# A change to a kernel

A Trainium2 kernel in raw Bass for eight cores. Each change is traced through the code before it is run; then its result is given, and at the end why.

## The inputs

From the reference program:

~~~python
D_MODEL = 2048
BATCH = 8
SEQ = 2048
DEPTH = 4
CHUNK = 64
QBLK = 128
EPS = 1e-6
A_HEADS = 8
A_NOPE = 128
A_ROPE = 64
A_VDIM = 128
A_QLORA = 512
A_KVLORA = 256
ROPE_THETA = 10000.0
B_HEADS = 8
B_HDIM = 128
B_PREV = 8
B_BAND = (B_PREV + 1) * CHUNK
REL_CLIP = 128
SG_WIDTH = D_MODEL
SG_GROUPS = 8
SG_LEN = 128
A_WIDTH = A_HEADS * A_VDIM
B_WIDTH = B_HEADS * B_HDIM
AB_WIDTH = A_WIDTH + B_WIDTH
AB_IN = A_QLORA + A_KVLORA + A_ROPE + 3 * B_WIDTH + AB_WIDTH
N_EVEN = (DEPTH + 1) // 2
N_ODD = DEPTH // 2
kernel_name = "hybrid_mla_bandattn_gmlp_sandwich_adaln"
def setup_inputs(seed: int = 0) -> dict:
    key = jax.random.key(seed)
    ks = jax.random.split(key, 20)
    f32 = jnp.float32
    nrm = lambda k, shp, s: jax.random.normal(k, shp, f32) * s
    return {
        "x": nrm(ks[0], (BATCH, SEQ, D_MODEL), 1.0),
        "c": nrm(ks[1], (BATCH, D_MODEL), 1.0),
        "w_mod": nrm(ks[2], (DEPTH, D_MODEL, 3 * D_MODEL), 0.5 * D_MODEL ** -0.5),
        "b_mod": nrm(ks[3], (DEPTH, 3 * D_MODEL), 0.01),
        "g_pre": 1.0 + nrm(ks[4], (DEPTH, D_MODEL), 0.05),
        "g_post": 1.0 + nrm(ks[5], (DEPTH, D_MODEL), 0.05),
        "ab_w_in": nrm(ks[6], (N_EVEN, D_MODEL, AB_IN), D_MODEL ** -0.5),
        "a_g_q": 1.0 + nrm(ks[7], (N_EVEN, A_QLORA), 0.05),
        "a_w_uq": nrm(ks[8], (N_EVEN, A_QLORA, A_HEADS * (A_NOPE + A_ROPE)), A_QLORA ** -0.5),
        "a_g_kv": 1.0 + nrm(ks[9], (N_EVEN, A_KVLORA), 0.05),
        "a_w_ukv": nrm(ks[10], (N_EVEN, A_KVLORA, A_HEADS * (A_NOPE + A_VDIM)), A_KVLORA ** -0.5),
        "b_rel_bias": nrm(ks[11], (N_EVEN, B_HEADS, 2 * REL_CLIP + 1), 0.5),
        "ab_w_out": nrm(ks[12], (N_EVEN, AB_WIDTH, D_MODEL), AB_WIDTH ** -0.5),
        "sg_w_in": nrm(ks[13], (N_ODD, D_MODEL, 3 * SG_WIDTH), D_MODEL ** -0.5),
        "sg_ln_g": 1.0 + nrm(ks[14], (N_ODD, SG_WIDTH), 0.05),
        "sg_ln_b": nrm(ks[15], (N_ODD, SG_WIDTH), 0.01),
        "sg_w_s": nrm(ks[16], (N_ODD, SG_GROUPS, SG_LEN, SG_LEN), 0.5 * SG_LEN ** -0.5),
        "sg_b_s": 1.0 + nrm(ks[17], (N_ODD, SG_GROUPS, SG_LEN), 0.05),
        "sg_w_out": nrm(ks[18], (N_ODD, SG_WIDTH, D_MODEL), SG_WIDTH ** -0.5),
    }
~~~

## The kernel

This version passes the check below. Parts that the changes do not touch are left out, as marked.

~~~python
import numpy as np
from contextlib import ExitStack
import concourse.bass as bass
import concourse.mybir as mybir
from concourse.bass_utils import run_bass_kernel_spmd
F32 = mybir.dt.float32
BF16 = mybir.dt.bfloat16
AF = mybir.ActivationFunctionType
ALU = mybir.AluOpType
AX = mybir.AxisListType
S = 2048
D = 2048
DEPTH = 4
EPS = 1e-6
NEG = -30000.0
CE = ("pe", "act", "dve", "pool")
class Tok:
    __slots__ = ("name", "w", "r", "closed", "pr", "psum", "at", "hold")
    ALL = []
    def __init__(self, name, psum=False):
        self.name = name
        self.psum = psum
        self.reset()
        Tok.ALL.append(self)
    def reset(self):
        self.w = {}
        self.r = {}
        self.pr = {}
        self.closed = False
        self.at = 0
        self.hold = 0
# ... lines 32 to 35 left out
class Prog:
# ... lines 37 to 76 left out
    def op(self, eng, fn, r=(), w=(), wp=(), sig=True, dma=False, wl=False):
# ... lines 78 to 111 left out
        for t in wp:
            _merge(waits, t.r)
            if not t.closed:
                _merge(waits, t.pr)
        if eng == "pe":
            waits.pop("pe", None)
        elif xs:
# ... lines 119 to 130 left out
            else:
                waits.pop(eng, None)
# ... lines 133 to 142 left out
        else:
            pr, pw, pwp = self.pend[eng]
# ... lines 145 to 159 left out
        self.stream[eng].append((waits, fn, inc))
        if self.hook is not None and not wl and not self.pend["pe"][0]:
            self.hook()
    def emit(self, eng, e):
        seen = {}
        for waits, fn, inc in self.stream[eng]:
            for k, v in waits.items():
                if seen.get(k, 0) >= v:
                    continue
                seen[k] = v
                e.wait_ge(self.semh(k), v)
            if fn is not None:
                ins = fn(e)
                if inc is not None:
# ... lines 174 to 176 left out
def build(depth=DEPTH, stop=None):
    Tok.ALL = []
    nc = bass.Bass("TRN2", target_bir_lowering=False)
    def din(name, shape, dt=F32):
        return nc.dram_tensor(name, list(shape), dt, kind="ExternalInput").ap()
    def dscr(name, shape, dt):
        return nc.dram_tensor(name, list(shape), dt).ap()
    x_in = din("x", [S, D])
    ccol = din("ccol", [128, 16])
    w_mod = din("w_mod", [4, D, 6144])
    b_mod = din("b_mod", [4, 6144])
# ... lines 188 to 196 stand in the diff
    crep = din("crep", [128, 16])
    ab_w_out = din("ab_w_out", [2, D, D])
    sg_w_in = din("sg_w_in", [2, D, 6144])
    lng_col = din("lng_col", [128, 32])
    lnb_col = din("lnb_col", [128, 32])
    sg_w_s = din("sg_w_s", [2, 8, 128, 128])
# ... lines 203 to 209 stand in the diff
    QN = dscr("QN", [8, 128, S], BF16)
    QR = dscr("QR", [4, 128, S], BF16)
    KN = dscr("KN", [8, 128, S], BF16)
    VA = dscr("VA", [S, 1024], BF16)
    BQ = dscr("BQ", [8, 128, S], BF16)
    BK = dscr("BK", [8, 128, S], BF16)
    BV = dscr("BV", [S, 1024], BF16)
    GT = dscr("GT", [S, D], BF16)
    UG = dscr("UG", [16, 128, S], BF16)
    VR = dscr("VR", [S, D], F32)
    es = ExitStack()
    with es:
        def sb(name, shape, dt):
            return es.enter_context(nc.sbuf_tensor(name, list(shape), dt))
        A = sb("A", [128, 16 * 2048], BF16)
        A3 = A[:].rearrange("p (k t) -> p k t", t=2048)
        AR = sb("AR", [128, 142 * 512], BF16)
        WB = [AR[:, 8192 * i:8192 * (i + 1)] for i in range(4)]
        SL = [AR[:, 32768 + 4096 * i:32768 + 4096 * (i + 1)] for i in range(8)]
        HB = [AR[:, 65536 + 2048 * i:65536 + 2048 * (i + 1)] for i in range(2)]
        row = AR[0:1, 69632:70656].bitcast(F32)
        brow = AR[0:1, 70656:71680].bitcast(F32)
        grow = AR[0:1, 71680:72704].bitcast(F32)
        PS = es.enter_context(nc.psum_tensor("PS", [128, 4096], F32))
        identb = sb("identb", [128, 128], BF16)
        onesb = sb("onesb", [128, 128], BF16)
# ... lines 236 to 248 stand in the diff
        H_t = [Tok("H%d" % i) for i in range(16)]
        HB_t = [Tok("HB%d" % i) for i in range(2)]
        PS_t = [Tok("PS%d" % i, psum=True) for i in range(8)]
        c_t = Tok("consts")
        st_t = [Tok("st%d" % i) for i in range(5)]
        row_t = Tok("row")
        brow_t = Tok("brow")
        grow_t = Tok("grow")
        M_t = [Tok("M%d" % i) for i in range(12)]
        X_t = {id(XS[0]): [Tok("XA%d" % i) for i in range(16)], id(XS[1]): [Tok("XB%d" % i) for i in range(16)],
               id(out): [Tok("out%d" % i) for i in range(16)], id(x_in): [Tok("xin%d" % i) for i in range(16)]}
        QN_t = [Tok("QN%d" % i) for i in range(8)]
        QR_t = [Tok("QR%d" % i) for i in range(4)]
        KN_t = [Tok("KN%d" % i) for i in range(8)]
        VA_t = Tok("VA")
        BQ_t = [Tok("BQ%d" % i) for i in range(8)]
        BK_t = [Tok("BK%d" % i) for i in range(8)]
        BV_t = Tok("BV")
        GT_t = [Tok("GT%d" % i) for i in range(4)]
        UG_t = [Tok("UG%d" % i) for i in range(16)]
        VR_t = [Tok("VR%d" % i) for i in range(16)]
        def H(i):
            return SL[i // 2][:, (i % 2) * 2048:(i % 2) * 2048 + 2048]
        def H32(i):
            return H(i).bitcast(F32)
        def Fs(j):
            return SL[j].bitcast(F32)
        def F_t(j):
            return [H_t[2 * j], H_t[2 * j + 1]]
        def bank(b):
            return PS[:, b * 512:(b + 1) * 512]
        def Ag(k, g):
            return A_t[k][4 * g:4 * g + 4]
        def mm(o, lhsT, rhs, start, stop, r, w, sig):
            P.op("pe", lambda e: e.matmul(o, lhsT, rhs, start=start, stop=stop), r=r, w=w, sig=sig)
        def act(o, i, func, r, w=(), wp=(), bias=None, scale=None, accum=None):
            kw = {}
            if bias is not None:
                kw["bias"] = bias
            if scale is not None:
                kw["scale"] = scale
            if accum is not None:
                kw["accum_out"] = accum
            P.op("act", lambda e: e.activation(out=o, in_=i, func=func, **kw), r=r, w=w, wp=wp)
        def ts(eng, o, i, s1, s2, op0, op1, r, w=(), wp=()):
            if s2 is None:
                P.op(eng, lambda e: e.tensor_scalar(o, i, s1, None, op0), r=r, w=w, wp=wp)
            else:
                P.op(eng, lambda e: e.tensor_scalar(o, i, s1, s2, op0, op1), r=r, w=w, wp=wp)
        def stt(eng, o, i0, sc, i1, op0, op1, r, w=(), wp=()):
            P.op(eng, lambda e: e.scalar_tensor_tensor(o, i0, sc, i1, op0, op1), r=r, w=w, wp=wp)
        def tt(eng, o, i0, i1, op, r, w=(), wp=()):
            P.op(eng, lambda e: e.tensor_tensor(o, i0, i1, op), r=r, w=w, wp=wp)
        def cp(eng, o, i, r, w=(), wp=()):
            P.op(eng, lambda e: e.tensor_copy(o, i), r=r, w=w, wp=wp)
        def recip(o, i, r, w=(), wp=()):
            P.op("dve", lambda e: e.reciprocal(o, i), r=r, w=w, wp=wp)
        def mset(eng, o, val, w=(), wp=()):
            P.op(eng, lambda e: e.memset(o, val), w=w, wp=wp)
        def dma(q, o, i, r=(), w=(), wp=(), slow=False):
            if slow:
                P.op(q, lambda e: e.dma_start(out=o, in_=i, allow_slow_non_contiguous=True), r=r, w=w, wp=wp, dma=True)
            else:
                P.op(q, lambda e: e.dma_start(out=o, in_=i), r=r, w=w, wp=wp, dma=True)
        def chk(name):
            if stop == name:
                raise _Stop()
        rr = {"bank": 0, "fm": 0, "w": 0, "st": 0, "b6": 0, "mod": 0}
        def nb():
            b = rr["bank"] % 8
            rr["bank"] += 1
            return b
        def nfm():
            b = 4 * (rr["fm"] % 2)
            rr["fm"] += 1
            return b
        plan = {"bufs": [], "fns": [], "ready": [], "k": 0, "issued": 0}
        WBUF = {"W%d" % i: (WB[i], [WB_t[i]]) for i in range(4)}
# ... lines 327 to 335 left out
        def wload_generic(buf, issue_fn):
            k = plan["k"]
            plan["k"] += 1
            if P.hook is None:
                plan["fns"].append(issue_fn)
                plan["ready"].append(max(t.at for t in WBUF[buf][1]))
                issue_fn()
            elif plan["issued"] <= k:
                wpump(k)
        def ring():
            rr["w"] += 1
            return "W%d" % ((rr["w"] - 1) % 4)
        def wload(src, nkc, ncols, bufcols=None, col_off=0, buf=None):
            bufcols = bufcols or ncols
            buf = buf or ring()
            ap, toks = WBUF[buf]
            view = ap[:, 0:nkc * bufcols].rearrange("p (k c) -> p k c", c=bufcols)
            def issue():
                P.op("pool", lambda e: e.dma_start(out=view[:, :, col_off:col_off + ncols], in_=src.rearrange("(k p) c -> p k c", p=128)),
                     w=toks, dma=True, wl=True)
            wload_generic(buf, issue)
            return view, toks
        def consts():
            dma("pool", identb[:], ident_d[:, :], w=[c_t])
# ... lines 360 to 371 stand in the diff
                return
            l, cg = mod_seq[n]
            c0 = (cg % 4) * 512
            dma("sp", brow, b_mod[l:l + 1, cg * 512:(cg + 1) * 512], w=[brow_t])
            if cg // 4 == 1:
                dma("sp", grow, g_pre[l:l + 1, c0:c0 + 512], w=[grow_t])
            elif cg // 4 == 2:
                dma("sp", grow, g_post[l:l + 1, c0:c0 + 512], w=[grow_t])
        def mod_group(l, cg, b=None):
# ... lines 381 to 385 left out
            wv, wt = wload(w_mod[l, :, cg * 512:(cg + 1) * 512], 16, 512)
            kind = cg // 4
            c0 = (cg % 4) * 512
            if b is None:
                b = nb()
            for kc in range(16):
                mm(bank(b)[0:1, :], csT[:, kc:kc + 1], wv[:, kc, :], kc == 0, kc == 15, r=wt + [c_t], w=[PS_t[b]], sig=(kc == 15))
            tt("dve", row, bank(b)[0:1, :], brow, ALU.add, r=[PS_t[b], brow_t], w=[row_t])
# ... lines 394 to 400 left out
        tail = []
# ... lines 402 to 409 left out
        def tick():
            keep = []
            for n, fn in tail:
                if n <= 1:
                    fn()
                else:
                    keep.append((n - 1, fn))
            tail[:] = keep
        def b6():
            rr["b6"] += 1
            return (rr["b6"] - 1) % 6
# ... lines 421 to 426 left out
        def norm_stages(l_out, l_next, Xprev, Xnext):
            AR_, BR_ = 6, 7
            cols = {}
# ... lines 430 to 435 left out
            def newst(t_):
                si = rr["st"] % 5
                rr["st"] += 1
                cols[t_] = (si, si * 12)
# ... lines 440 to 448 left out
            def s2(t_):
                si, c = cols[t_]
                s_ = [st_t[si]]
                y, x = Fs(ys(t_)), Fs(xs(t_))
                h, ht = HB[t_ % 2], HB_t[t_ % 2]
                act(h, x, AF.Square, r=F_t(xs(t_)), w=s_ + [ht], accum=st[:, c + 7:c + 8])
                act(st[:, c + 8:c + 9], st[:, c + 7:c + 8], AF.Sqrt, r=s_, w=s_, bias=EPS, scale=1.0 / D)
                recip(st[:, c + 9:c + 10], st[:, c + 8:c + 9], r=s_, w=s_)
                stt("dve", y, x, st[:, c + 9:c + 10], Fs(AR_), ALU.mult, ALU.mult, r=F_t(xs(t_)) + F_t(AR_) + s_, w=F_t(ys(t_)))
                tt("pool", h, y, Fs(BR_), ALU.add, r=F_t(ys(t_)) + F_t(BR_), w=[ht])
                ht.hold += 1
            def s3(t_):
                h, ht = HB[t_ % 2], HB_t[t_ % 2]
                ht.hold -= 1
                for q in range(2):
                    b = 6 + q
                    tp = bank(b).bitcast(BF16)
                    for j in range(8):
                        fc = 8 * q + j
                        o, i_ = tp[:, j * 128:(j + 1) * 128], h[:, fc * 128:(fc + 1) * 128]
                        P.op("pe", lambda e, o=o, i_=i_: e.transpose(o, i_, identb[:]), r=[ht, c_t], w=[PS_t[b]], sig=(j == 7))
                    dst = A3[:, 8 * q:8 * q + 8, t_ * 128:(t_ + 1) * 128]
                    src = tp.rearrange("p (c t) -> p c t", t=128)
                    act(dst, src, AF.Copy, r=[PS_t[b]], w=[A_t[8 * q + j][t_] for j in range(8)])
            def hold2(t_):
                return F_t(xs(t_)) + F_t(ys(t_)) + F_t(AR_) + F_t(BR_)
            return load, newst, s1, s2, s3, cols, hold2
        def norm0():
            rep_load(6, 1)
            rep_load(7, 0)
# ... lines 479 to 492 stand in the diff
            for cg in range(4):
                ws.append(wload(w_out_l[:, cg * 512:(cg + 1) * 512], 16, 512, buf=bufs[cg]))
            rep_load(0, l * 3 + 2)
            load(0)
            def more():
                load(1)
                if make_h:
                    rep_load(6, l * 3 + 4)
                    rep_load(7, l * 3 + 3)
            if not tail:
# ... lines 503 to 508 left out
            for u, (t_, cg) in enumerate(units):
                wv, wt = ws[cg]
                if cg == 0:
                    newst(t_)
                b = b6()
                for kc in range(16):
                    mm(bank(b), A3[:, kc, t_ * 128:(t_ + 1) * 128], wv[:, kc, :], kc == 0, kc == 15,
# ... lines 516 to 520 left out
                act(bank(b), bank(b), AF.Square, r=[PS_t[b]], w=[st_t[si]] if cg == 0 else [], wp=[] if cg == 0 else [st_t[si]],
                    accum=st[:, c + cg:c + cg + 1])
# ... lines 523 to 538 left out
        def fm_unit(wv, wt, cols, nkc, rhs_fn, b, tg, M=128):
            for kc in range(nkc):
                rhs, rt = rhs_fn(kc, tg)
                mm(bank(b)[0:M, :], wv[:, kc, cols], rhs, kc == 0, kc == nkc - 1, r=wt + rt, w=[PS_t[b]], sig=(kc == nkc - 1))
            tick()
        def fm_block(wv, wt, cols, nkc, rhs_fn, b0, M=128, banks=None):
            for kc in range(nkc):
                for tg in range(4):
                    rhs, rt = rhs_fn(kc, tg)
                    b = b0 + tg
                    mm(bank(b)[0:M, :], wv[:, kc, cols], rhs, kc == 0, kc == nkc - 1, r=wt + rt, w=[PS_t[b]], sig=(kc == nkc - 1))
        def rhs_A(kc, tg):
            return A3[:, kc, tg * 512:(tg + 1) * 512], Ag(kc, tg)
        def tm_tile(t_, rhs_fn, nkc, lhs_fn):
            b = nb()
            for kc in range(nkc):
                lhsT, lt = lhs_fn(kc, t_)
                rhs, rt = rhs_fn(kc)
                mm(bank(b), lhsT, rhs, kc == 0, kc == nkc - 1, r=lt + rt, w=[PS_t[b]], sig=(kc == nkc - 1))
            return b
        def lhs_A(kc, t_):
            return A3[:, kc, t_ * 128:(t_ + 1) * 128], [A_t[kc][t_]]
        ev = {"i": 0}
        def evac_copy(o, i_, r, w=(), wp=()):
            ev["i"] += 1
            if ev["i"] % 2 == 0:
# ... lines 565 to 638 stand in the diff
                b0 = nfm()
                fm_block(wkv, wkt, slice(h * 256, h * 256 + 128), 2, rhs_ckv, b0)
                hi = eh[ek % 4]
                ek += 1
                for tg in range(4):
# ... lines 644 to 698 stand in the diff
                return H(12 + k // 4)[:, 512 * (k % 4):512 * (k % 4) + 512 * n], PTA_t[k:k + n]
            def slab(c0):
                if len(mods) > 12:
                    mods.pop(0)()
                return wload(w_in[:, c0:c0 + 512], 16, 512)
            def fm_cols(c0, dst, dst_t):
                for blk in range(8):
                    if blk % 4 == 0:
                        wv_, wt_ = slab(c0 + blk * 128)
                    b0 = nfm()
                    fm_block(wv_, wt_, slice((blk % 4) * 128, (blk % 4) * 128 + 128), 16, rhs_A, b0)
                    o, ot = stage(4 * (blk % 2), 4)
                    for tg in range(4):
                        evac_copy(o[:, tg * 512:(tg + 1) * 512], bank(b0 + tg), r=[PS_t[b0 + tg]], w=[ot[tg]])
                    dma("sp", dst[blk], o, r=ot, w=[dst_t[blk]])
            def tm_cols(c0, fn, dst, dst_t):
                wv_, wt_ = slab(c0)
                for t_ in range(16):
                    b = tm_tile(t_, lambda kc: (wv_[:, kc, :], wt_), 16, lhs_A)
                    o, ot = stage(t_ % 8, 1)
                    fn(o, bank(b), r=[PS_t[b]], w=ot)
                    dma("sp", dst[t_ * 128:(t_ + 1) * 128, :], o, r=ot, wp=[dst_t])
            fm_cols(832, BQ, BQ_t)
            early(0)
            fm_cols(1856, BK, BK_t)
            for cg in range(2):
                tm_cols(2880 + cg * 512, evac_copy, BV[:, cg * 512:(cg + 1) * 512], BV_t)
            early(1)
            for cg in (0, 2, 1, 3):
                tm_cols(3904 + cg * 512, lambda o, i_, r, w: act(o, i_, AF.Silu, r=r, w=w), GT[:, cg * 512:(cg + 1) * 512], GT_t[cg])
                if cg == 2:
                    early(2)
            while len(mods) > 12:
                mods.pop(0)()
# ... lines 733 to 739 stand in the diff
                ch.w = dict(parent.w)
                ch.r = dict(parent.r)
                ch.pr = dict(parent.pr)
                ch.closed = parent.closed
        def tok_join(parent, children):
            w, r, pr = {}, {}, {}
            for ch in children:
                _merge(w, ch.w)
                _merge(r, ch.r)
                _merge(r, ch.w)
                _merge(pr, ch.pr)
            parent.w, parent.r, parent.pr, parent.closed = w, r, pr, True
        SS_t = [Tok("SS%d" % k) for k in range(16)]
        KV_t = [Tok("KV%d" % k) for k in range(8)]
        PTA_t = [Tok("PTA%d" % k) for k in range(8)]
        PTB_t = [Tok("PTB%d" % k) for k in range(4)]
        TP_t = [Tok("TP%d" % k) for k in range(4)]
# ... lines 757 to 781 left out
        def attn(i, KRz):
# ... lines 783 to 816 left out
            TP = [H(14)[:, k * 256:(k + 1) * 256] for k in range(4)]
            bt = [H32(15)[:, k * 256:(k + 1) * 256] for k in range(2)]
            scl = {"a": 192.0 ** -0.5, "b": 128.0 ** -0.5}
            def kv(kind, n):
                k = 2 * (n % 2) + (kind == "b")
                lo, mid, hi = kvr[k]
# ... lines 823 to 868 left out
            def run(mods):
# ... lines 870 to 900 left out
                def s_stage(x):
# ... lines 902 to 905 left out
                    kind, n, G, first, last, tl, masks, bias = it
# ... lines 907 to 946 left out
                def pv_stage(x):
# ... lines 948 to 950 left out
                    kind, n, G, first, last, tl, masks, bias = it
# ... lines 952 to 963 left out
                def evict(x, kind, n, G, ob):
# ... lines 965 to 978 left out
                    def trans():
                        tb_ = take_o()
                        tp = bank(tb_).bitcast(BF16)
                        for q in range(2):
                            o, i_ = tp[:, q * 128:(q + 1) * 128], TP[ti][:, q * 128:(q + 1) * 128]
# ... lines 984 to 1014 left out
        def odd_layer(i):
            w_in = sg_w_in[i]
# ... lines 1017 to 1056 left out
            for cg in range(4):
                wu, wut = wload(w_in[:, cg * 512:(cg + 1) * 512], 16, 512, buf=Wn(2 * (cg % 2)))
                wg, wgt = wload(w_in[:, 4096 + cg * 512:4096 + (cg + 1) * 512], 16, 512, buf=Wn(2 * (cg % 2) + 1))
                for cb in range(4):
                    fc = cg * 4 + cb
                    cs_ = slice(cb * 128, (cb + 1) * 128)
# ... lines 1063 to 1133 left out
            for t_ in range(16):
                c = (t_ % 4) * 32
                s_ = [BN_t[t_ % 4]]
                for cg in range(4):
                    u += 1
                    wv, wt = vs[cg]
# ... lines 1140 to 1146 left out
                    if cg == 3:
                        P.op("dve", lambda e, o=bn[:, c + 24:c + 26], i_=bn[:, c:c + 24]: e.bn_aggr(o, i_), r=s_, w=s_)
                        act(bn[:, c + 26:c + 27], bn[:, c + 25:c + 26], AF.Sqrt, r=s_, w=s_, bias=EPS, scale=1.0)
                        recip(bn[:, c + 27:c + 28], bn[:, c + 26:c + 27], r=s_, w=s_)
                        stt("dve", bn[:, c + 28:c + 29], bn[:, c + 24:c + 25], -1.0, bn[:, c + 27:c + 28], ALU.mult, ALU.mult, r=s_, w=s_)
                        vn = H(14 + t_ % 2)
                        for k_ in range(4):
                            act(vn[:, k_ * 512:(k_ + 1) * 512], bank(held[k_]), AF.Identity, r=[PS_t[held[k_]]] + s_, wp=[H_t[14 + t_ % 2]],
                                bias=bn[:, c + 28:c + 29], scale=bn[:, c + 27:c + 28])
                        for q in range(4):
                            tasks.setdefault(u + 1 + q, []).append(later([H_t[10], H_t[12 + t_ % 2], H_t[14 + t_ % 2]] + F_t(4), lambda t_=t_, q=q: spatial(t_, q)))
                    for fn in tasks.pop(u, []):
                        fn()
            for u_ in sorted(tasks):
                for fn in tasks[u_]:
                    tail.append((u_ - u, fn))
            tail.append((max(tasks) - u, lambda: (tok_join(H_t[11], TM_t), tok_join(row_t, BN_t + [LN_t]))))
            return [Wn(2), Wn(3), Wn(0), Wn(1)]
        TM_t = [Tok("TM%d" % k) for k in range(2)]
        LN_t = Tok("LN")
        def whole():
            consts()
            chk("const")
# ... lines 1170 to 1177 stand in the diff
                if l == 0:
                    mods = [(lambda b=None, cg=cg: mod_group(0, cg, b)) for cg in range(8, 12)]
                    mods += [(lambda b=None, l1=l1, cg=cg: mod_group(l1, cg, b)) for l1 in (1, 2) for cg in range(12)]
                elif l == 2:
# ... lines 1182 to 1188 stand in the diff
                    w_out_l = ab_w_out[i]
                else:
                    bufs = odd_layer(i)
                    w_out_l = sg_w_out[i]
                chk("mix%d" % l)
                Xnext = out if l + 1 == depth else XS[(l + 1) % 2]
                out_norm(l, w_out_l, Xcur, Xnext, l + 1 < depth, bufs)
                chk("out%d" % l)
                Xcur = Xnext
            tail_flush()
        def reset_all():
            P.reset()
            for t in Tok.ALL:
# ... lines 1202 to 1207 left out
            tail[:] = []
# ... lines 1209 to 1216 left out
        fin = {}
# ... lines 1218 to 1220 left out
        with nc.Block() as block:
# ... lines 1222 to 1234 left out
            def _(e):
                P.emit("sp", e)
        build.stats = {e: len(s) for e, s in P.stream.items()}
    return nc
def _host_inputs(inputs, b):
    f = np.float32
    x = np.ascontiguousarray(inputs["x"][b], dtype=f)
    c = np.asarray(inputs["c"][b], dtype=f)
    def col(v):
        return np.ascontiguousarray(np.asarray(v, dtype=f).reshape(-1, 128).T)
    def cols(m):
        return np.ascontiguousarray(np.concatenate([col(m[l]) for l in range(m.shape[0])], axis=1))
    tab = np.asarray(inputs["b_rel_bias"], dtype=f)
    kk = np.arange(64)[:, None]
    cc = np.arange(320)[None, :]
    idx = np.minimum(cc - kk + 128, 256)
    TB = tab[:, :, idx]
    tb4 = np.full((2, 8, 128, 256), NEG, dtype=f)
    tb4[:, :, 0:64, :] = TB[:, :, :, 0:256]
    tb4[:, :, 64:128, 64:256] = TB[:, :, :, 0:192]
    tb3 = np.empty((2, 8, 128, 128), dtype=f)
    tb3[:, :, 0:64, :] = TB[:, :, :, 128:256]
    tb3[:, :, 64:128, :] = TB[:, :, :, 64:192]
    crep = np.ascontiguousarray(np.broadcast_to(tab[:, :, 256].reshape(1, 16), (128, 16)), dtype=f)
# ... lines 1259 to 1271 stand in the diff
        "ident": np.eye(128, dtype=f), "ropecs": cs,
    }
    return {k: np.ascontiguousarray(np.asarray(v, dtype=f)) for k, v in d.items()}
_NC = {}
def kernel(**inputs):
    inputs = {k: np.asarray(v) for k, v in inputs.items()}
    if DEPTH not in _NC:
        _NC[DEPTH] = build(DEPTH)
    nc = _NC[DEPTH]
    shared = None
    in_maps = []
    for b in range(8):
        m = _host_inputs(inputs, b) if shared is None else dict(shared)
        if shared is None:
            shared = m
        else:
            m["x"] = np.ascontiguousarray(inputs["x"][b], dtype=np.float32)
            m["ccol"] = np.ascontiguousarray(np.asarray(inputs["c"][b], dtype=np.float32).reshape(-1, 128).T)
        in_maps.append(m)
    res = run_bass_kernel_spmd(nc, in_maps, core_ids=list(range(8)))
    return np.stack([np.asarray(r["out"]) for r in res.results], axis=0).astype(np.float32)
~~~

## The check

Each version is built for the chip and then run in the instruction-level simulator with its race detector on. The run must end, and the outputs must be finite and agree with the reference within bounds. A version can fail by a data race, a semaphore race, a deadlock, NaN or inf, wrong values, a read of memory that it has not written, or a refusal by the build. The simulator fills memory that was never written with NaN and refuses most reads of bytes that still belong to an earlier tile. The race detector takes semaphore waits and drains, with what follows from them, as order. Queue order serves between TensorE's matmuls and transposes, except in the row-tile case below; on another engine it does not order a compute instruction's write after an earlier compute instruction's read, whatever the distance. It also counts as data races, when nothing orders them, two engines on one PSUM bank and 32-partition quadrant, reads included; two matmuls from different row tiles of one tiling mode into one bank and quadrant; and two Pool instructions in which different Q7 cores both read or both write the same 16 partitions, the cores being counted from each operand's start partition. A wait on an engine's compute instruction covers its earlier compute instructions. Most reads of SBUF or PSUM bytes last written under another tensor's name are refused, padding included.

## Change 1, to the kernel above

~~~diff
--- before.py
+++ after.py
@@ -188,9 +188,9 @@
     g_pre = din("g_pre", [4, D])
     g_post = din("g_post", [4, D])
     ab_w_in = din("ab_w_in", [2, D, 5952])
-    gq_col = din("gq_col", [128, 8])
+    a_g_q = din("a_g_q", [2, 512])
     a_w_uq = din("a_w_uq", [2, 512, 1536])
-    gkv_col = din("gkv_col", [128, 4])
+    a_g_kv = din("a_g_kv", [2, 256])
     a_w_ukv = din("a_w_ukv", [2, 256, 2048])
     tb4 = din("tb4", [2, 8, 128, 256])
     tb3 = din("tb3", [2, 8, 128, 128])
@@ -203,7 +203,7 @@
     sg_b_s = din("sg_b_s", [2, 1024])
     sg_w_out = din("sg_w_out", [2, D, D])
     ident_d = din("ident", [128, 128])
-    ropecs = din("ropecs", [128, S])
+    ropecs = din("ropecs", [128, 1024])
     out = nc.dram_tensor("out", [S, D], F32, kind="ExternalOutput").ap()
     XS = [dscr("XA", [S, D], F32), dscr("XB", [S, D], F32)]
     MROW = dscr("MROW", [12, D], F32)
@@ -236,13 +236,10 @@
         onesf = sb("onesf", [128, 128], F32)
         csT = sb("csT", [128, 16], BF16)
         ccol_t = AR[:, 71680:71712].bitcast(F32)
-        gq_t = sb("gq_t", [128, 8], F32)
-        gkv_t = sb("gkv_t", [128, 4], F32)
         crep_t = sb("crep_t", [128, 16], F32)
         lng_t = AR[:, 69632 + 256:69632 + 288].bitcast(F32)
         lnb_t = AR[:, 69632 + 288:69632 + 320].bitcast(F32)
         st = sb("st", [128, 60], F32)
-        fold3 = sb("fold3", [128, 192], BF16)
         P = Prog(nc, es)
         A_t = [[Tok("A%d_%d" % (k, t)) for t in range(16)] for k in range(16)]
         WB_t = [Tok("WB%d" % i) for i in range(4)]
@@ -360,12 +357,8 @@
             mset("dve", onesb[:], 1.0, wp=[c_t])
             mset("dve", onesf[:], 1.0, wp=[c_t])
             dma("sp", ccol_t, ccol[:, :], w=[grow_t])
-            dma("sp", gq_t[:], gq_col[:, :], wp=[c_t])
-            dma("sp", gkv_t[:], gkv_col[:, :], wp=[c_t])
             dma("sp", crep_t[:], crep[:, :], wp=[c_t])
             act(csT[:], ccol_t, AF.Silu, r=[grow_t], wp=[c_t])
-            mset("dve", fold3[:], 0.0, w=[c_t])
-            tt("dve", fold3[:, 64:128], identb[:, 0:64], identb[:, 64:128], ALU.add, r=[c_t], w=[c_t])
         mod_seq = [(0, cg) for cg in (4, 5, 6, 7, 0, 1, 2, 3, 8, 9, 10, 11)] + [(l, cg) for l in (1, 2, 3) for cg in range(12)]
         def mod_pre(n):
             if n >= len(mod_seq):
@@ -479,14 +472,15 @@
             load, newst, s1, s2, s3, cols, hold2 = norm_stages(None, 0, x_in, None)
             load(0)
             load(1)
-            for t_ in range(16):
-                newst(t_)
-                s2(t_)
+            def step(t_):
+                if t_ < 16:
+                    newst(t_)
+                    s2(t_)
                 if t_ + 2 < 16:
                     load(t_ + 2)
-                if t_ >= 1:
+                if 1 <= t_ <= 16:
                     s3(t_ - 1)
-            tail.append((0, lambda: s3(15)))
+            return step
         def out_norm(l, w_out_l, Xprev, Xnext, make_h, bufs):
             load, newst, s1, s2, s3, cols, hold2 = norm_stages(l, l + 1, Xprev, Xnext)
             ws = []
@@ -565,74 +559,102 @@
                 act(o, i_, AF.Copy, r=r, w=w, wp=wp)
             else:
                 cp("dve", o, i_, r=r, w=w, wp=wp)
-        def even_layer(i, mods):
+        LRN_t = [Tok("LR%d" % k) for k in range(6)]
+        RT_t = [Tok("RT%d" % i) for i in range(4)]
+        def rope_tm(src, srct, ngr, t_, ta, tb, dst, rtok, wtok):
+            cs_ = H32(0)[:, t_ * 64:t_ * 64 + 64]
+            c_b = cs_[:, 0:32].unsqueeze(1).to_broadcast([128, 2 * ngr, 32])
+            s_b = cs_[:, 32:64].unsqueeze(1).to_broadcast([128, 2 * ngr, 32])
+            v3 = src.rearrange("p (g c) -> p g c", c=32)
+            tt("dve", ta.rearrange("p (g c) -> p g c", c=32), v3, c_b, ALU.mult, r=srct + [H_t[0]], w=[rtok])
+            tt("dve", tb.rearrange("p (g c) -> p g c", c=32), v3, s_b, ALU.mult, r=srct + [H_t[0]], wp=[rtok])
+            ta4, tb4_, d4 = [z.rearrange("p (g h c) -> p g h c", h=2, c=32) for z in (ta, tb, dst)]
+            tt("dve", d4[:, :, 0, :], ta4[:, :, 0, :], tb4_[:, :, 1, :], ALU.subtract, r=[rtok], w=[wtok])
+            tt("dve", d4[:, :, 1, :], ta4[:, :, 1, :], tb4_[:, :, 0, :], ALU.add, r=[rtok], wp=[wtok])
+        def even_layer(i, mods, pre):
             w_in = ab_w_in[i]
-            CS = Fs(4)
-            dma("sp", CS, ropecs[:, :], w=F_t(4))
-            cqn = [H(0), H(1), H(2), H(3)]
-            ckvn = [H(4), H(5)]
-            sq_h = [H32(6), H32(7)]
-            rst_h = H32(11)
-            Tt = H(11)[:, 1024:1536]
+            tok_split(H_t[1], LRN_t[0:3])
+            dma("sp", H32(0), ropecs[:, :], w=[H_t[0]])
+            gq_r, gkv_r = H32(1)[:, 0:512], H32(1)[:, 512:768]
+            ta_s, tb_s = H32(1)[:, 768:832], H32(1)[:, 832:896]
+            dma("sp", gq_r, a_g_q[i:i + 1, :].broadcast_to([128, 512]), w=[LRN_t[0]])
+            dma("sp", gkv_r, a_g_kv[i:i + 1, :].broadcast_to([128, 256]), wp=[LRN_t[0]])
+            tok_split(row_t, LRN_t[3:6])
+            rw = AR[:, 69632:70656]
+            cq_s, ckv_s, KT = rw[:, 0:512], rw[:, 512:768], rw[:, 768:960]
+            mset("dve", KT, 0.0, w=[LRN_t[5]])
+            wv, wt = wload(w_in[:, 0:512], 16, 512)
+            wv1, wt1 = wload(w_in[:, 512:832], 16, 320)
+            bc_, bd_ = ring(), ring()
+            cq_ap, cq_tk = WBUF[bc_]
+            ck_ap, ck_tk = WBUF[bd_]
+            cqn = [cq_ap[:, 2048 * k:2048 * k + 2048] for k in range(4)]
+            ckvn = [ck_ap[:, 2048 * k:2048 * k + 2048] for k in range(2)]
             KRz = [(H(10), H_t[10]), (HB[1], HB_t[1])]
-            foldA, foldB = fold3[:, 64:192], fold3[:, 0:128]
-            def kr_fold(src_bank, tg):
-                tt("dve", Tt, bank(src_bank), CS[:, tg * 512:(tg + 1) * 512], ALU.mult, r=[PS_t[src_bank]] + F_t(4), w=[H_t[11]])
-                for fold, (dst, dst_tok) in zip((foldA, foldB), KRz):
-                    bf = nb()
-                    mm(bank(bf), fold, Tt, True, True, r=[H_t[11], c_t], w=[PS_t[bf]], sig=True)
-                    evac_copy(dst[:, tg * 512:(tg + 1) * 512], bank(bf), r=[PS_t[bf]], wp=[dst_tok])
-            def lowrank_group(wv, wt, ncb, g_t, gcol0, outs, with_kr):
-                for tg in range(4):
-                    for cb in range(ncb):
-                        for kc in range(16):
-                            mm(bank(cb), wv[:, kc, cb * 128:(cb + 1) * 128], A3[:, kc, tg * 512:(tg + 1) * 512],
-                               kc == 0, kc == 15, r=wt + Ag(kc, tg), w=[PS_t[cb]], sig=(kc == 15))
-                        tick()
-                    if with_kr:
-                        for kc in range(16):
-                            mm(bank(2), wv[:, kc, 256:384], A3[:, kc, tg * 512:(tg + 1) * 512],
-                               kc == 0, kc == 15, r=wt + Ag(kc, tg), w=[PS_t[2]], sig=(kc == 15))
-                    sbk = 4 + (tg % 2)
-                    for cb in range(ncb):
-                        sq = sq_h[cb % 2][:, (cb // 2 % 2) * 512:(cb // 2 % 2) * 512 + 512]
-                        sq_tok = H_t[6 + cb % 2]
-                        act(sq, bank(cb), AF.Square, r=[PS_t[cb]], w=[sq_tok])
-                        mm(bank(sbk), onesf[:], sq, cb == 0, cb == ncb - 1, r=[sq_tok, c_t], w=[PS_t[sbk]], sig=True)
-                    rst = rst_h[:, 0:512]
-                    act(rst, bank(sbk), AF.Sqrt, r=[PS_t[sbk]], w=[H_t[11]], bias=EPS, scale=1.0 / (ncb * 128))
-                    recip(rst, rst, r=[H_t[11]], w=[H_t[11]])
-                    for cb in range(ncb):
-                        o, ot = outs[cb]
-                        stt("dve", o[:, tg * 512:(tg + 1) * 512], bank(cb), g_t[:, gcol0 + cb:gcol0 + cb + 1], rst, ALU.mult, ALU.mult,
-                            r=[PS_t[cb], H_t[11], c_t], wp=[ot])
-                    if with_kr:
-                        kr_fold(2, tg)
-            wv, wt = wload(w_in[:, 0:512], 16, 512)
-            wv1, wt1 = wload(w_in[:, 512:832], 16, 320, bufcols=384)
-            lowrank_group(wv, wt, 4, gq_t, i * 4, [(cqn[k], H_t[k]) for k in range(4)], False)
-            chk("g0")
-            ts("dve", wv1[:, :, 320:352], wv1[:, :, 288:320], -1.0, None, ALU.mult, None, r=wt1, wp=wt1)
-            cp("dve", wv1[:, :, 352:384], wv1[:, :, 256:288], r=wt1, wp=wt1)
-            lowrank_group(wv1, wt1, 2, gkv_t, i * 2, [(ckvn[k], H_t[4 + k]) for k in range(2)], True)
+            lr = {"n": 0}
+            def lr_stats(t_, bc, bk):
+                lr["n"] += 1
+                sc = H32(1)[:, 896 + 8 * (t_ % 2):904 + 8 * (t_ % 2)]
+                tk = [LRN_t[1 + t_ % 2]]
+                act(cq_s, bank(bc), AF.Square, r=[PS_t[bc]], w=[LRN_t[3]] + tk, scale=512.0 ** -0.5, accum=sc[:, 0:1])
+                act(ckv_s, bank(bk)[:, 0:256], AF.Square, r=[PS_t[bk]], w=[LRN_t[4]], wp=tk, scale=256.0 ** -0.5, accum=sc[:, 1:2])
+                act(sc[:, 2:4], sc[:, 0:2], AF.Sqrt, r=tk, w=tk, bias=EPS, scale=1.0)
+                recip(sc[:, 4:6], sc[:, 2:4], r=tk, w=tk)
+                stt("dve", cq_s, bank(bc), sc[:, 4:5], gq_r, ALU.mult, ALU.mult, r=[PS_t[bc], LRN_t[0]] + tk, w=[LRN_t[3]])
+                stt("dve", ckv_s, bank(bk)[:, 0:256], sc[:, 5:6], gkv_r, ALU.mult, ALU.mult, r=[PS_t[bk], LRN_t[0]] + tk, w=[LRN_t[4]])
+                rope_tm(bank(bk)[:, 256:320], [PS_t[bk]], 1, t_, ta_s, tb_s, KT[:, 64:128], RT_t[0], LRN_t[5])
+            def lr_trans(t_):
+                b = 6 + t_ % 2
+                tp = bank(b).bitcast(BF16)
+                srcs = [(cq_s[:, 128 * k:128 * k + 128], LRN_t[3]) for k in range(4)]
+                srcs += [(ckv_s[:, 128 * k:128 * k + 128], LRN_t[4]) for k in range(2)]
+                srcs += [(KT[:, 64:192], LRN_t[5]), (KT[:, 0:128], LRN_t[5])]
+                for j, (i_, tk) in enumerate(srcs):
+                    o = tp[:, j * 128:(j + 1) * 128]
+                    P.op("pe", lambda e, o=o, i_=i_: e.transpose(o, i_, identb[:]), r=[tk, c_t], w=[PS_t[b]], sig=(j == 7))
+                ts_ = slice(t_ * 128, (t_ + 1) * 128)
+                act(cq_ap.rearrange("p (k t) -> p k t", t=2048)[:, :, ts_], tp[:, 0:512].rearrange("p (k t) -> p k t", t=128), AF.Copy,
+                    r=[PS_t[b]], wp=cq_tk)
+                act(ck_ap.rearrange("p (k t) -> p k t", t=2048)[:, :, ts_], tp[:, 512:1024].rearrange("p (k t) -> p k t", t=128), AF.Copy,
+                    r=[PS_t[b]], wp=ck_tk)
+            if pre is not None:
+                pre(0)
+                pre(1)
+            for t_ in range(16):
+                if pre is not None:
+                    pre(t_ + 2)
+                bc = b6()
+                for kc in range(16):
+                    mm(bank(bc), A3[:, kc, t_ * 128:(t_ + 1) * 128], wv[:, kc, :], kc == 0, kc == 15,
+                       r=[A_t[kc][t_]] + wt, w=[PS_t[bc]], sig=(kc == 15))
+                tick()
+                if t_ > 0:
+                    lr_trans(t_ - 1)
+                bk = b6()
+                for kc in range(16):
+                    mm(bank(bk)[:, 0:320], A3[:, kc, t_ * 128:(t_ + 1) * 128], wv1[:, kc, :], kc == 0, kc == 15,
+                       r=[A_t[kc][t_]] + wt1, w=[PS_t[bk]], sig=(kc == 15))
+                tick()
+                lr_stats(t_, bc, bk)
             chk("g1")
             if len(mods) > 12:
                 mods.pop(0)()
+            lr_trans(15)
+            for k in range(2):
+                dma("sp", KRz[k][0], ck_ap[:, 4096 + 2048 * k:6144 + 2048 * k], r=ck_tk, w=[KRz[k][1]])
+            tok_join(H_t[1], LRN_t[0:3])
+            tok_join(row_t, LRN_t[3:6])
             wkv, wkt = wload(a_w_ukv[i], 2, 2048)
             wkv4 = wkv.rearrange("p k (h c) -> p k h c", c=256)
             bq_ = ring()
-            wq4 = WBUF[bq_][0].rearrange("p (k h c) -> p k h c", k=4, c=256)
+            wq4 = WBUF[bq_][0][:, 0:6144].rearrange("p (k h c) -> p k h c", k=4, c=192)
             wqt = WBUF[bq_][1]
             def wq_issue():
-                for kc in range(4):
-                    o, i_ = wq4[:, kc, :, 0:192], a_w_uq[i, kc * 128:(kc + 1) * 128, :].rearrange("p (h c) -> p h c", c=192)
-                    P.op("pool", lambda e, o=o, i_=i_: e.dma_start(out=o, in_=i_),
-                         w=wqt if kc == 0 else [], wp=[] if kc == 0 else wqt, dma=True, wl=True)
+                P.op("pool", lambda e: e.dma_start(out=WBUF[bq_][0][:, 0:6144].rearrange("p (k c) -> p k c", c=1536), in_=a_w_uq[i].rearrange("(k p) c -> p k c", p=128)),
+                     w=wqt, dma=True, wl=True)
             wload_generic(bq_, wq_issue)
-            ts("dve", wq4[:, :, :, 192:224], wq4[:, :, :, 160:192], -1.0, None, ALU.mult, None, r=wqt, wp=wqt)
-            cp("dve", wq4[:, :, :, 224:256], wq4[:, :, :, 128:160], r=wqt, wp=wqt)
             def rhs_ckv(kc, tg):
-                return ckvn[kc][:, tg * 512:(tg + 1) * 512], [H_t[4 + kc]]
+                return ckvn[kc][:, tg * 512:(tg + 1) * 512], ck_tk
             eh = [12, 13, 14, 15]
             ek = 0
             for h in range(8):
@@ -644,55 +666,54 @@
                     evac_copy(H(hi)[:, tg * 512:(tg + 1) * 512], bank(b0 + tg), r=[PS_t[b0 + tg]], wp=[H_t[hi]])
                 dma("sp", KN[h], H(hi), r=[H_t[hi]], w=[KN_t[h]])
             for t_ in range(16):
+                hi = eh[ek % 4]
+                ek += 1
                 for half in range(2):
                     b = tm_tile(t_, lambda kc: (wkv4[:, kc, 4 * half:4 * half + 4, 128:256], wkt), 2,
-                                lambda kc, t2: (ckvn[kc][:, t2 * 128:(t2 + 1) * 128], [H_t[4 + kc]]))
-                    hi = eh[ek % 4]
-                    ek += 1
-                    o = H(hi)[:, 0:512]
-                    evac_copy(o, bank(b), r=[PS_t[b]], w=[H_t[hi]])
-                    dma("sp", VA[t_ * 128:(t_ + 1) * 128, half * 512:(half + 1) * 512], o, r=[H_t[hi]], wp=[VA_t])
+                                lambda kc, t2: (ckvn[kc][:, t2 * 128:(t2 + 1) * 128], ck_tk))
+                    evac_copy(H(hi)[:, half * 512:half * 512 + 512], bank(b), r=[PS_t[b]], wp=[H_t[hi]])
+                dma("sp", VA[t_ * 128:(t_ + 1) * 128, :], H(hi)[:, 0:1024], r=[H_t[hi]], wp=[VA_t])
             chk("kv")
-            tok_split(H_t[11], RT_t)
-            pend_fold = []
-            def fold_go():
-                pr, tg, tp, o, ot, fin = pend_fold.pop(0)
-                bf = nb()
-                T0, T1 = [H(11)[:, (2 * tp + k) * 512:(2 * tp + k + 1) * 512] for k in range(2)]
-                mm(bank(bf), foldA, T0, True, False, r=[RT_t[2 * tp], c_t], w=[PS_t[bf]], sig=False)
-                mm(bank(bf), foldB, T1, False, True, r=[RT_t[2 * tp + 1], c_t], w=[PS_t[bf]], sig=True)
-                evac_copy(o[:, tg * 512:(tg + 1) * 512], bank(bf), r=[PS_t[bf]], wp=[ot])
-                if fin:
-                    dma("sp", QR[pr], o, r=[ot], w=[QR_t[pr]])
+            tok_split(H_t[3], RT_t[2:4])
+            qr_p = []
+            def qr_trans():
+                t_ = qr_p.pop(0)
+                QT = H(3)[:, 512 * (t_ % 2):512 * (t_ % 2) + 512]
+                b = nb()
+                tp = bank(b).bitcast(BF16)
+                for j in range(4):
+                    o, i_ = tp[:, j * 128:(j + 1) * 128], QT[:, j * 128:(j + 1) * 128]
+                    P.op("pe", lambda e, o=o, i_=i_: e.transpose(o, i_, identb[:]), r=[RT_t[2 + t_ % 2], c_t], w=[PS_t[b]], sig=(j == 3))
+                hs = 4 + (t_ // 4) % 2
+                sv = H(hs).rearrange("p (j t) -> p j t", t=512)
+                act(sv[:, :, (t_ % 4) * 128:(t_ % 4) * 128 + 128], tp[:, 0:512].rearrange("p (j t) -> p j t", t=128), AF.Copy,
+                    r=[PS_t[b]], wp=[H_t[hs]])
+                if t_ % 4 == 3:
+                    tg = t_ // 4
+                    dma("sp", QR[:, :, tg * 512:(tg + 1) * 512].rearrange("j p t -> p j t"), sv, r=[H_t[hs]], wp=QR_t)
+            def qr_unit(t_):
+                b = nb()
+                for kc in range(4):
+                    mm(bank(b), cqn[kc][:, t_ * 128:(t_ + 1) * 128], wq4[:, kc, :, 128:192], kc == 0, kc == 3,
+                       r=wqt + cq_tk, w=[PS_t[b]], sig=(kc == 3))
+                rope_tm(bank(b), [PS_t[b]], 8, t_, H32(2)[:, 0:512], H32(2)[:, 512:1024], H(3)[:, 512 * (t_ % 2):512 * (t_ % 2) + 512],
+                        H_t[2], RT_t[2 + t_ % 2])
+                qr_p.append(t_)
             for h in range(8):
-                b0 = nfm()
-                for kc in range(4):
-                    for tg in range(4):
-                        mm(bank(b0 + tg), wq4[:, kc, h, 0:128], cqn[kc][:, tg * 512:(tg + 1) * 512], kc == 0, kc == 3,
-                           r=wqt + [H_t[kc]], w=[PS_t[b0 + tg]], sig=(kc == 3))
                 hi = eh[ek % 4]
                 ek += 1
                 for tg in range(4):
-                    evac_copy(H(hi)[:, tg * 512:(tg + 1) * 512], bank(b0 + tg), r=[PS_t[b0 + tg]], wp=[H_t[hi]])
+                    b = nb()
+                    for kc in range(4):
+                        mm(bank(b), wq4[:, kc, h, 0:128], cqn[kc][:, tg * 512:(tg + 1) * 512], kc == 0, kc == 3,
+                           r=wqt + cq_tk, w=[PS_t[b]], sig=(kc == 3))
+                    act(H(hi)[:, tg * 512:(tg + 1) * 512], bank(b), AF.Copy, r=[PS_t[b]], wp=[H_t[hi]])
+                    if tg % 2 == 0:
+                        qr_unit(2 * h + tg // 2)
+                    elif qr_p:
+                        qr_trans()
                 dma("sp", QN[h], H(hi), r=[H_t[hi]], w=[QN_t[h]])
-                if h % 2 == 0:
-                    continue
-                hi = eh[ek % 4]
-                ek += 1
-                for tg in range(4):
-                    tp = tg % 2
-                    for k in range(2):
-                        br = nb()
-                        for kc in range(4):
-                            mm(bank(br), wq4[:, kc, h - 1 + k, 128:256], cqn[kc][:, tg * 512:(tg + 1) * 512],
-                               kc == 0, kc == 3, r=wqt + [H_t[kc]], w=[PS_t[br]], sig=(kc == 3))
-                        tt("dve", H(11)[:, (2 * tp + k) * 512:(2 * tp + k + 1) * 512], bank(br), CS[:, tg * 512:(tg + 1) * 512], ALU.mult,
-                           r=[PS_t[br]] + F_t(4), w=[RT_t[2 * tp + k]])
-                    pend_fold.append((h // 2, tg, tp, H(hi), H_t[hi], tg == 3))
-                    if len(pend_fold) > 1:
-                        fold_go()
-                fold_go()
-            tok_join(H_t[11], RT_t)
+            tok_join(H_t[3], RT_t[2:4])
             chk("q")
             early, at_run = attn(i, KRz)
             def stage(k, n):
@@ -733,7 +754,6 @@
             chk("inproj")
             at_run(mods)
         bt_t = [Tok("bt%d" % i) for i in range(2)]
-        RT_t = [Tok("RT%d" % i) for i in range(4)]
         def tok_split(parent, children):
             assert not parent.hold
             for ch in children:
@@ -1170,8 +1190,7 @@
             for cg in (4, 5, 6, 7, 0, 1, 2, 3):
                 mod_group(0, cg)
             chk("mod")
-            norm0()
-            chk("norm0")
+            step0 = norm0()
             Xcur = x_in
             for l in range(depth):
                 mods = []
@@ -1182,7 +1201,7 @@
                     mods = [(lambda b=None, cg=cg: mod_group(3, cg, b)) for cg in range(12)]
                 i = l // 2
                 if l % 2 == 0:
-                    even_layer(i, mods)
+                    even_layer(i, mods, step0 if l == 0 else None)
                     while mods:
                         mods.pop(0)()
                     bufs = [ring() for _ in range(4)]
@@ -1259,13 +1278,14 @@
     half = 32
     freqs = (10000.0 ** (-np.arange(half, dtype=f) / f(half))).astype(f)
     ang = (np.arange(S, dtype=f)[None, :] * freqs[:, None]).astype(f)
-    cs = np.concatenate([np.cos(ang), np.cos(ang), np.sin(ang), np.sin(ang)], 0).astype(f)
+    cs = np.concatenate([np.cos(ang), np.sin(ang)], 0).astype(f)
+    cs = cs.reshape(64, 16, 128).transpose(2, 1, 0).reshape(128, 1024)
     d = {
         "x": x, "ccol": col(c),
         "w_mod": inputs["w_mod"], "b_mod": inputs["b_mod"],
         "g_pre": inputs["g_pre"], "g_post": inputs["g_post"],
-        "ab_w_in": inputs["ab_w_in"], "gq_col": cols(np.asarray(inputs["a_g_q"])), "a_w_uq": inputs["a_w_uq"],
-        "gkv_col": cols(np.asarray(inputs["a_g_kv"])), "a_w_ukv": inputs["a_w_ukv"],
+        "ab_w_in": inputs["ab_w_in"], "a_g_q": inputs["a_g_q"], "a_w_uq": inputs["a_w_uq"],
+        "a_g_kv": inputs["a_g_kv"], "a_w_ukv": inputs["a_w_ukv"],
         "tb4": tb4, "tb3": tb3, "crep": crep, "ab_w_out": inputs["ab_w_out"],
         "sg_w_in": inputs["sg_w_in"], "lng_col": cols(np.asarray(inputs["sg_ln_g"])), "lnb_col": cols(np.asarray(inputs["sg_ln_b"])),
         "sg_w_s": inputs["sg_w_s"], "sg_b_s": np.asarray(inputs["sg_b_s"], dtype=f).reshape(2, 1024), "sg_w_out": inputs["sg_w_out"],
~~~

### Trace

1. The diff, hunk by hunk.
- Inputs: `gq_col`/`gkv_col` become rows `a_g_q`, `a_g_kv`; `ropecs` becomes [128, 1024].
- SBUF: `gq_t`, `gkv_t`, `fold3` go, with their loads in `consts`.
- `norm0`: returns `step(t_)`, which does newst, s2, load, s3 of the tile before. PSUM banks 6 and 7.
- `even_layer`: low-rank part becomes token-major. Constants go in H(0), H(1); staging `cq_s`, `ckv_s`, `KT` in `rw = AR[:, 69632:70656]`, tokens `LRN_t[3:6]` split from `row_t`; results go into two ring weight buffers `bc_`, `bd_`.
- Weights `wq` become 192 columns per head, in a ring buffer. VA goes out as one DMA per tile. QR is transposed on TensorE from H(3), through H(4)/H(5).
- `whole`: `step0` goes to layer 0. Host: `cs` reshaped.

2. Rope arithmetic. `ta` is v·cos, `tb` is v·sin, in groups of 32. First half: `ta4[0] - tb4_[1]` = x0·cos − x1·sin; second half: `ta4[1] + tb4_[0]` = x1·cos + x0·sin. Host table: [64, 2048] reshaped (64, 16, 128), transposed to (128, 16, 64), so partition p, columns 64t..64t+63 hold cos then sin of token 128t+p. `H32(0)[:, t_*64:t_*64+64]` reads just that. The values are right.

3. Space in H(1): 512 + 256 + 64 + 64 = 896, plus 16 scratch = 912 of 1024 fp32 columns. `rw`: 512 + 256 + 192 = 960 of 1024. No overlap inside either. `KT[:, 64:128]` is the key; columns 0:64 and 128:192 are the memset zeros. Slice 64:192 puts the key on partitions 0-63 and slice 0:128 on 64-127, so both padded copies are fully written.

4. Does `step` feed A3 in time? `pre(0)`: s2(0), load(2). `pre(1)`: s2(1), load(3), s3(0). At t_=0, `pre(2)`: s2(2), load(4), s3(1). At t_=7, `pre(9)` gives s3(8). At t_=14, `pre(16)` gives s3(15); `pre(17)` does nothing. Tile t_ is always transposed before its matmuls, and `A_t[kc][t_]` carries the wait. The slots of `xs`/`ys` are left out.

5. Banks in the loop: b6 yields 0 to 5; `lr_trans` uses 6 or 7; s3 uses both, under `PS_t` tokens. Tokens close this.

6. Do the two ring buffers that now hold activations stay alive? Let `wv` take slot s. Then `wv1` takes s+1, `bc_` s+2 and `bd_` s+3. After the loop comes
`if len(mods) > 12: mods.pop(0)()`.
At l = 0, mods has 4 + 24 = 28 entries, so it runs `mod_group(0, 8)`, whose `wload(w_mod[...], 16, 512)` passes no buf and calls `ring()`: slot s. Then `wkv` takes s+1 and `bq_ = ring()` takes s+2, which is `bc_`, the buffer of `cqn`. `wq_issue` writes columns 0:6144 of it, that is cqn[0], cqn[1] and cqn[2] whole, with `w=wqt`, the same token as `cq_tk`. The later `mm(bank(b), wq4[:, kc, h, 0:128], cqn[kc]...)` multiplies weights by weights. The tokens order this load after the transposes' evacuation, so it is no race: the query projections of layer 0 are finite and wrong. At l = 2, with mods of 12, no pop occurs; `wkv` takes s and `bq_` takes s+1, harmless.

7. The same pop meets the staging rows. `tok_split(row_t, LRN_t[3:6])` is still open; `tok_join(row_t, LRN_t[3:6])` comes after the pop and after `lr_trans(15)`. `mod_group` does
`tt("dve", row, bank(b)[0:1, :], brow, ALU.add, r=[PS_t[b], brow_t], w=[row_t])`
with `row = AR[0:1, 69632:70656]`, partition 0 of all of `rw`. Its token is the parent, which knows nothing of `cq_s`, `ckv_s` or `KT`. Afterwards `lr_trans(15)` has TensorE read `cq_s`, `ckv_s` and `KT` on all 128 partitions, with `r=[tk, c_t]`, tk among `LRN_t[3:6]`.

8. Does any other wait order that TensorE read against the VectorE write? The transposes wait for the last writers of `LRN_t[3:6]`, which are the stt and rope ops of `lr_stats(15)`, earlier on VectorE than the `row` add. They also wait on bank 6 + 15 % 2 = 7, last read by the ScalarE copies of t_=13 or s3(15). Could the bank serve as the link? The add reads bank b from `nb()`. Eight start-up `mod_group` calls took banks 0 to 7 and the layer-0 low-rank loop uses only `b6`, so by the printed lines b = 0, not 7. The transposes thus do not wait for the add's read. In the other direction the add waits for TensorE's sixteen matmuls into bank 0, issued before the transposes, so that wait does not cover them. `wait_ge` on VectorE at an earlier count says nothing of a later instruction; the Trainium skill's architecture page states that engines synchronise only through semaphores. The 2-byte reads of partition 0 and the fp32 write of the same bytes are unordered.

9. Can the left-out lines 394 to 400 rescue it? They would have to hold TensorE back until after the add. They follow the add in `mod_group`; what is printed of them is nothing, and the transposes' own token lists contain no `row_t`. The verdict rests on the printed lists.

10. Remaining places. KRz copies read `ck_ap` columns 4096:8192, written from the seventh and eighth transposes of each tile, with `r=ck_tk`; the ring does not return to `bd_` before these copies. `wq_issue`: 4 × 1536 = 6144 columns fit 8192. QR: `sv` is [128, 4, 512], one DMA per four tiles, `wp=QR_t`; the 16 units over h = 0..7 (2h and 2h+1) are popped one behind, at tg 1 and 3, each time leaving none. `H_t[2]` scratch in `rope_tm` is all VectorE. `RT_t[2:4]` alternate, and TensorE's reads release them. No fault appears here.

11. Weighing. Two faults arise from the one mods pop in layer 0. The overwritten `cqn` gives wrong values, seen only at the end by comparison. The `row` write against the transposes of tile 15 has no order either way, and the race detector meets it while running, before any comparison. The forecast is a data race on the `rw` bytes of partition 0, with wrong values as the result behind it.

Verdict before the run: it fails with a data race (chance of passing: 3 in 100).

### Result

The version failed with a data race.

~~~text
RaceCondition: Single-core race (core 0)
WRITE(AR) without proper synchronization with prior op READ(AR) which is PE instruction #1033, but this WRITE is only synchronized with PE instructions through #1032.
Prior Instruction I-1189 :  PE Matmult out=[dt.bfloat16@PS_set+7168:[[8192, 128], [1, 128]]] in=[dt.bfloat16@identb_set:[[128, 128], [1, 128]], dt.bfloat16@AR_set+69632:[[72704, 128], [1, 128]]] start_tensor_calc=True stop_tensor_calc=True is_transpose=True tile_size=(128, 128) tile_position=(0, 0) 
Current Instruction I-36744 : DVE TensorTensor out=[dt.float32@AR_set+34816:[[36352, 1], [1, 512]]] in=[dt.float32@PS_set:[[4096, 1], [1, 512]], dt.float32@AR_set+35328:[[36352, 1], [1, 512]]] op=AluOpType.add  update:S[s_dve]++1
~~~

## Trying a fix

Steps 7 and 8 found it: DVE I-36744 is the `row` add in `mod_group(0, 8)`, reading bank 0; PE #1033 is `lr_trans(15)`'s first transpose into bank 7, just after matmul #1032. Moving the pop behind `chk("q")` also mends step 6's overwritten `cqn`.

~~~diff
--- before.py
+++ after.py
@@ -638,6 +638,4 @@
                 lr_stats(t_, bc, bk)
             chk("g1")
-            if len(mods) > 12:
-                mods.pop(0)()
             lr_trans(15)
             for k in range(2):
@@ -716,4 +714,6 @@
             tok_join(H_t[3], RT_t[2:4])
             chk("q")
+            if len(mods) > 12:
+                mods.pop(0)()
             early, at_run = attn(i, KRz)
             def stage(k, n):
~~~

Now `row_t` is joined before the add, which therefore waits for the transposes. `wkv` and `wq` take slots s and s+1; the popped group takes s+2 after the last `cqn` read. The number and order of groups stay the same. The risk is a second fault in parts that never ran, the QR path or the attention, or in the later reuse of a scratch area such as `ta_s` under `RT_t[0]` beside `H_t[1]`. Probably it passes. Chance of passing: 76 in 100.

The patched version passed the check.

The run confirms that the moved pop clears the race and that the version then passes; the patched version was not run on a chip. The patch cures the fault: the `row` add now follows the join. It gives up only the place of the group's sixteen matmuls between `lr_stats(15)` and `lr_trans(15)`. No run tested the `cqn` cure by itself; it rests on the slot count.

## Why change 1 failed

A write that names a parent token sees nothing of the children between split and join. The message shows what was missing: the write had no wait, direct or through other waits, that reaches the read issued before it could be ordered. The kernel before the change has the same pop, but there `row_t` is not split at that point and the latents lie in H(0) to H(5). The values are at risk on the chip too: the Trainium skill's architecture page says engines synchronise only through semaphores, so token 1920's latents may be overwritten first.

The trace in hindsight. Steps 7 and 8 decided it, and they hold. Step 9's doubt about the left-out lines is settled: nothing there orders the add and the read. Step 4 left the `xs`/`ys` slots unchecked for want of lines; the patched version passed with them as they are.

Step 6's second fault was never seen in a run, since the race stopped the failing version first. Its words "weights by weights" go too far for kc = 3: by its own count `wq_issue` overwrites only cqn[0] to cqn[2], so cqn[3] keeps its latents; the sums would be wrong all the same.

To carry over. When a change moves data into a scratch region by splitting its token, check every call between split and join that still names the parent token. Where ring buffers hold live results, also count every ring draw until their last read, including ones made by interleaved tasks.
